# A change to a kernel

A Trainium2 kernel in raw Bass. Each change is traced through the code before it is run; then its result is given, and at the end why.

## The inputs

From the reference program:

~~~python
D_MODEL = 1024
BATCH = 1
SEQ = 2048
DEPTH = 1
DEC_BATCH = 8
DEC_SEQ = 8
PAST_LEN = 8192
PAGE_SIZE = 128
MIX_DIM = D_MODEL
SSD_D_INNER = MIX_DIM // 2
SSD_HEAD_DIM = 64
SSD_HEADS = SSD_D_INNER // SSD_HEAD_DIM
SSD_GROUPS = 2
SSD_HEADS_PER_GROUP = SSD_HEADS // SSD_GROUPS
D_STATE = 128
CONV_K = 4
CONV_DIM = SSD_D_INNER + 2 * SSD_GROUPS * D_STATE
CHUNK = 128
ATTN_DIM = MIX_DIM - SSD_D_INNER
ATTN_HEAD_DIM = 64
N_HEADS = ATTN_DIM // ATTN_HEAD_DIM
N_KV_HEADS = 2
Q_PER_KV = N_HEADS // N_KV_HEADS
KV_DIM = N_KV_HEADS * ATTN_HEAD_DIM
WINDOW = 128
N_BUCKETS = 32
MAX_EXACT = N_BUCKETS // 2
MAX_DISTANCE = 128
N_MEM = 256
CA_HEADS = 4
CA_HEAD_DIM = 128
CA_DIM = CA_HEADS * CA_HEAD_DIM
D_FF = -(-8 * D_MODEL // (3 * 256)) * 256
IN_DIM = SSD_D_INNER + CONV_DIM + SSD_HEADS + ATTN_DIM + 2 * KV_DIM
EPS = 1e-6
kernel_name = 'hymba_ssd_swa_sink_t5_xattn_step'
~~~

The reference program's inputs, by name, type and shape:

~~~text
x_prompt: float32 [1, 2048, 1024]
x_sample: float32 [8, 8, 1024]
mem_prompt: float32 [1, 256, 1024]
state_conv: float32 [1, 8, 3, 1024]
state_ssm: float32 [1, 8, 8, 64, 128]
cache_swa_k: float32 [1, 8, 128, 2, 64]
cache_swa_v: float32 [1, 8, 128, 2, 64]
cache_mem_k: float32 [1, 8, 256, 4, 128]
cache_mem_v: float32 [1, 8, 256, 4, 128]
rel_bias: float32 [32, 8]
g_mix: float32 [1, 1024]
w_in: float32 [1, 1024, 2312]
conv_w: float32 [1, 4, 1024]
conv_b: float32 [1, 1024]
dt_bias: float32 [1, 8]
a_log: float32 [1, 8]
d_skip: float32 [1, 8]
g_ssd_norm: float32 [1, 512]
sinks: float32 [1, 8]
w_out: float32 [1, 1024, 1024]
g_cross: float32 [1, 1024]
g_mem: float32 [1, 1024]
w_cq: float32 [1, 1024, 512]
w_ck: float32 [1, 1024, 512]
w_cv: float32 [1, 1024, 512]
w_co: float32 [1, 512, 1024]
g_ffn: float32 [1, 1024]
w_gate: float32 [1, 1024, 2816]
w_up: float32 [1, 1024, 2816]
w_down: float32 [1, 2816, 1024]
g_final: float32 [1024]
~~~

## The kernel

This version passes the check below. Parts that the changes do not touch are left out, as marked.

~~~python
from contextlib import ExitStack
from itertools import chain
import concourse.bass as bass
from concourse import mybir
F32 = mybir.dt.float32
F32R = mybir.dt.float32r
I32 = mybir.dt.int32
ALU = mybir.AluOpType
ACT = mybir.ActivationFunctionType
AX_X = mybir.AxisListType.X
P = 128
D = 1024
KT = D // P
SEQ = 2048
TB = 512
NBLK = SEQ // TB
C = TB // P
# ... lines 18 to 59 left out
def panel_order():
    order = [("I", 0, role) for role in FIRST]
    for b in range(NBLK):
        order += [("W", b, n) for n in range(KT)]
        if b + 1 < NBLK:
            order += [("I", b + 1, role) for role in WIN1]
        order += [("Q", b, n) for n in range(CH)]
        if b + 1 < NBLK:
            order += [("I", b + 1, role) for role in WIN2]
        order += [("O", b, n) for n in range(4)]
        if b + 1 < NBLK:
# ... lines 71 to 73 left out
def panel_parts(key, w_in, w_out, w_cq, w_co, w_gate, w_up, w_down):
    def cols(w, c, n=P):
        return w[:, c:c + n].rearrange("(k p) n -> p k n", p=P)
    stage, _, i = key
    if stage == "I":
        role, j = i
        if role == "q":
            return [(P, 0, 64, cols(w_in, COL_Q + 64 * j, 64)),
                    (P, 64, 64, cols(w_in, COL_Q + 256 + 64 * j, 64))], KT, 1
        c0 = {"k": COL_K, "v": COL_V, "x": COL_X, "z": COL_Z}[role] + j * P
        return [(P, 0, P, cols(w_in, c0))], KT, 1
    if stage == "W":
        c = slice(i * P, i * P + P)
# ... lines 87 to 89 left out
    if stage == "Q":
        return [(P, 0, P, cols(w_cq, i * P))], KT, 1
# ... lines 92 to 99 left out
    return [(P, 0, P, cols(w_gate if kind == "gate" else w_up, f * P))], KT, 1
# ... lines 101 to 114 left out
def rsqrt(dve, v, r, t):
    dve.tensor_scalar(r.bitcast(I32), v.bitcast(I32), 1, None, ALU.arith_shift_right)
    dve.drain()
    dve.tensor_scalar(r.bitcast(I32), r.bitcast(I32), -1.0, float(0x5F3759DF), ALU.mult, ALU.add)
    dve.drain()
    for _ in range(3):
        dve.scalar_tensor_tensor(t, r, -0.5, r, ALU.mult, ALU.mult)
        dve.drain()
        dve.tensor_tensor(t, t, v, ALU.mult)
        dve.drain()
        dve.scalar_tensor_tensor(r, t, 1.5, r, ALU.add, ALU.mult)
        dve.drain()
def build(nc, x_prompt, x_sample, mem_prompt, state_conv, state_ssm, cache_swa_k, cache_swa_v,
# ... lines 128 to 144 left out
    pos = {key: n for n, key in enumerate(order)}
# ... lines 146 to 150 left out
    LAST = pos[("F", NBLK - 1, ffn_steps()[0])]
# ... lines 152 to 156 left out
    for n, (parts, _, _) in enumerate(panels):
# ... lines 158 to 164 left out
    for n, (stage, b, i) in enumerate(order):
# ... lines 166 to 184 left out
    for b in range(NBLK):
# ... lines 186 to 192 left out
        use = [t for t in use if t[1] == "r" or b + 1 < NBLK]
        for j, (_, kind, i) in enumerate(use):
            x_tiles.append((kind, b + (kind == "n"), i))
            x_before.append(w0 + 4 if j < XR else min(w0 + use[j - XR][0] + (4 if b == 0 else 6), NPAN))
    x_index = {t: n for n, t in enumerate(x_tiles)}
    def x_uses(n):
        return 16 * (n // XR + 1)
    with ExitStack() as whole:
# ... lines 201 to 214 left out
        small = sb("small", [P, 12, 16])
# ... lines 216 to 337 left out
        rx = held("rx", [P, 3, 16])
        RB = diag[:]
        ssx = rx[:, 0, :]
# ... lines 341 to 451 left out
        with front as (blk, f):
# ... lines 453 to 513 left out
            def _(pool):
# ... lines 515 to 535 left out
                for b2 in range(2):
                    for t in range(TS):
                        rows = slice(b2 * 64 + t, b2 * 64 + t + 57, TS)
# ... lines 539 to 553 left out
            def _(act):
# ... lines 555 to 591 left out
                for j in range(QJ):
                    for v in range(KV):
                        r_ = slice(64 * v, 64 * v + 64)
# ... lines 595 to 661 left out
            def _(dve):
                def token_r(n):
# ... lines 664 to 666 left out
                    rsqrt(dve, nrmS[:, 1:2], nrmS[:, 2:3], nrmS[:, 3:4])
# ... lines 668 to 689 left out
                for bp in range(4):
                    for b2 in range(2):
                        c0 = (2 * bp + b2) * TS
                        rows = slice(64 * b2, 64 * b2 + 64)
# ... lines 694 to 745 left out
                for a in range(2):
                    ps = G[:, 3 + a, 0:2 * (WIN + S)].rearrange("p (c k) -> p c k", c=2)
                    cs2 = slice(2 * a, 2 * a + 2)
# ... lines 749 to 762 left out
                for bb in range(NB):
                    t = slice(bb * TS, bb * TS + TS)
# ... lines 765 to 805 left out
                rsqrt(dve, ssS[:, 1, :], ssS[:, 2, :], ssS[:, 3, :])
# ... lines 807 to 809 left out
                for v in range(KV):
                    r_ = slice(64 * v, 64 * v + 64)
# ... lines 812 to 859 left out
            def _(pe):
# ... lines 861 to 904 left out
                for bb in range(NB):
                    r = slice(64 * (bb % 2), 64 * (bb % 2) + 64)
# ... lines 907 to 959 left out
                for bb in range(NB):
                    r = slice(64 * (bb % 2), 64 * (bb % 2) + 64)
# ... lines 962 to 1023 left out
                for bb in range(NB):
                    r = slice(32 * (bb % 4), 32 * (bb % 4) + 32)
# ... lines 1026 to 1041 left out
                for g in range(2):
                    for b4 in range(4):
                        r = slice(32 * b4, 32 * b4 + 32)
# ... lines 1045 to 1060 left out
                        if h == CH - 1:
                            last.then_inc(f["wc"], 1)
                new_state(4, 6)
                pe.wait_ge(f["so_sb"], 4)
                turn_rows(3)
                new_state(6, NB)
                pe.wait_ge(f["x_sb"], 3)
                state_back(4, NB)
        names = ([f"w_in{r}" for r in range(XRAW)] + [f"xt_in{r}" for r in range(XR)]
                 + ["hi_ready", "lo_ready", "lin_out", "ev_A", "ev_D", "made", "consts",
                    "x0_in0", "x0_in1", "x0_in2", "x0_in3", "bias_in", "mem_in", "ssq", "mem_ok",
                    "slab_in0", "slab_in1", "slab_in2", "slab_in3", "piece", "piece_ev", "turned", "bias_ev", "xT0_out", "km_hi", "km_lo",
                    "x_in0", "x_in1", "x_sq", "x_t", "x_ev", "x_out0", "x_out1", "rx_ready", "r_out",
                    "rb_in", "km_in", "y_out0", "y_out1", "scratch_out",
                    "n1_t", "n1_h", "n1_l", "n2_h", "n2_l", "n3_t", "n3_h", "n3_l",
                    "sq_done", "sqsum_done", "tok", "diag_done", "rb", "rf", "gf", "y_t", "y_ev",
                    "cacc0", "x_silu", "z_silu", "k_hi", "q_hi", "cq_hi", "cq_lo",
                    "xs", "xmax", "xexp", "xprob", "xpt", "xptsb", "xo", "o_hi", "o_lo",
                    "hid_hi", "hid_lo",
                    "dt_p", "dt_sb", "v_t", "v_ev", "dt_t", "dt_r", "dt_e", "dt_u", "dt_l", "da", "rda", "cum", "ex",
                    "xtok", "btok", "diff", "E", "yoff", "xdd", "st", "M", "yd", "y_done", "ysq", "ynorm",
                    "yt", "yt_hi", "yt_lo",
                    "sc", "sc_free", "nmax", "prob", "pn", "pt", "ptsb", "pv_done", "att_hi", "att_lo",
                    "S_in", "S_row_in", "S_g", "S_hid", "S_y", "S_yt", "S_h", "S_sq", "S_out", "tail", "tail_sb", "tail_out"])
        stream = prompt.enter_context(ExitStack())
        s = {n: stream.enter_context(nc.semaphore("m_" + n)) for n in names}
        def x_chunk_in(sp, c):
            if c >= C + 2:
                sp.wait_ge(s["x_t"], c - 1)
                sp.wait_ge(s["x_sq"], c - 1)
            sp.dma_start(xin[:, c % 2, :], x_prompt[0, c * P:c * P + P, :]).then_inc(s[f"x_in{c % 2}"], 16)
        def x_chunk_out(sp, c):
# ... lines 1093 to 1099 stand in the diff
            act.wait_ge(s[f"x0_in{c}"] if c < C else s[f"x_in{c % 2}"], 16 if c < C else 16 * ((c - C) // 2 + 1))
            if c < C:
                src, junk = xin0[:, c, :], T2[:].rearrange("p a n -> p (a n)")
            else:
                if c >= C + 2:
                    act.wait_ge(s[f"x_out{c % 2}"], 16 * ((c - C) // 2))
                src, junk = xin[:, c % 2, :], xout[:, c % 2].rearrange("p i t -> p (i t)")
            act.activation(junk, src, ACT.Square, accum_out=ssx[:, c:c + 1]).then_inc(s["x_sq"], 1)
            act.drain()
            if c >= C:
                act.wait_ge(s["x_t"], c + 1)
                act.activation(xout[:, c % 2], L[:, 0:2, :].rearrange("p a (i t) -> p (a i) t", t=P), ACT.Copy)\
                   .then_inc(s["x_ev"], 1)
        def x_chunk_pe(pe, c):
            if c < C:
                pe.wait_ge(s[f"x0_in{c}"], 16)
                if c >= 2:
                    pe.wait_ge(s["x_ev"], c - 1)
                src, dst = xin0[:, c, :], G[:, 2 * (c % 2):2 * (c % 2) + 2, :]
            else:
                pe.wait_ge(s[f"x_in{c % 2}"], 16 * ((c - C) // 2 + 1))
                pe.wait_ge(s["x_ev"], c)
                src, dst = xin[:, c % 2, :], L[:, 0:2, :]
            for i in range(KT):
                last = pe.transpose(dst[:, i // 4, (i % 4) * P:(i % 4) * P + P], src[:, i * P:i * P + P], ident[:])
            last.then_inc(s["x_t"], 1)
        def x_chunk_dve(dve, c):
            dve.wait_ge(s["x_t"], c + 1)
# ... lines 1128 to 1139 stand in the diff
                  + [("V", h) for h in range(CH)] + [("kt", c) for c in range(2)])
        piece_index = {piece: n for n, piece in enumerate(PIECES)}
# ... lines 1142 to 1149 stand in the diff
                pe.matmul(G[:, 1 + i, :], flip[:], toep[:, 2 * i:2 * i + 2, :], start=True, stop=True)\
                  .then_inc(s["turned"], 1)
        def turn_bias_act(act):
            for i in range(4):
                act.wait_ge(s["turned"], i + 1)
                act.activation(bias[:, 2 * i:2 * i + 2, :], G[:, 1 + i, :].rearrange("p (h k) -> p h k", h=2), ACT.Copy)\
                   .then_inc(s["bias_ev"], 1)
        def piece_pe(pe, e):
            kind, i = e
            n = piece_index[e]
            out = G[:, 5, :]
            if n >= 1:
                pe.wait_ge(s["piece_ev"], n)
            if kind == "mn":
                if i == 0:
                    pe.wait_ge(s["mem_ok"], 2)
                for a in range(2):
                    for c in range(2):
                        last = pe.transpose(out[:, a * NMEM + c * P:a * NMEM + c * P + P],
                                            mem[:, c, (2 * i + a) * P:(2 * i + a) * P + P], ident[:])
            elif kind == "K":
                pe.wait_ge(s[f"slab_in{i}"], 16)
                for k in range(KT):
                    last = pe.matmul(out[:, 0:NMEM], slab[:, i, k, :], mnT[:, k, :], start=(k == 0), stop=(k == KT - 1))
            elif kind == "V":
                pe.wait_ge(s[f"slab_in{i}"], 32)
                for c in range(2):
                    for k in range(KT):
                        last = pe.matmul(out[:, c * P:c * P + P], mnT[:, k, c * P:c * P + P], slab[:, i, k, :],
                                         start=(k == 0), stop=(k == KT - 1))
            else:
                for h in range(CH):
# ... lines 1182 to 1200 left out
        def memory_norm(dve):
            dve.wait_ge(s["ssq"], 2)
            v, r, t = small[:, 1, 0:2], small[:, 2, 0:2], small[:, 3, 0:2]
            dve.tensor_scalar(v, small[:, 0, 0:2], 1.0 / D, EPS, ALU.mult, ALU.add)
            dve.drain()
            rsqrt(dve, v, r, t)
            for c in range(2):
                dve.tensor_scalar(mem[:, c, :], mem[:, c, :], r[:, c:c + 1], None, ALU.mult).then_inc(s["mem_ok"], 1)
        main = nc.Block(no_gpsimd_drain=True)
        with main as blk:
            STEPS = ffn_steps()
            down_index = {step[1:]: d for d, step in enumerate(step for step in STEPS if step[0] == "down")}
            def unit(b, u):
                return (u % 4, u // 4) if b == 0 else (u // 2, u % 2)
            BEATS = {("x", 0): 1, ("q", 2): 2, ("x", 1): 1, ("q", 3): 2, ("z", 0): 2, ("z", 1): 2}
            def n_slot(b, i):
                return i % XR if b == 0 else x_index[("n", b, i)] % XR
            def w_rhs(k):
                return (ym_h[:, k, :], ym_l[:, k, :]) if k < 4 else (q_h[:, k - 4, :], q_l[:, k - 4, :])
            @blk.sync
            def _(sp):
                def load_panel(n):
                    if n >= LAST + XRAW:
                        sp.wait_ge(s["lin_out"], first_out[n - XRAW + 1])
                    elif n >= LAST + RING:
                        sp.wait_ge(s["lo_ready"], LAST)
                    elif RING <= n < LAST:
                        sp.wait_ge(s["lo_ready"], n - RING + 1)
                    for dst, src in panel_dmas(raw_of(n), panels[n][0]):
                        sp.dma_start(dst, src).then_inc(s[f"w_in{raw_place(n)}"], 16)
                def load_x_tile(t):
                    kind, b, i = x_tiles[t]
                    if t >= XR:
                        kind0, b0, i0 = x_tiles[t - XR]
                        if kind0 == "n":
                            sp.wait_ge(s["n1_l"], KT * b0 + i0 + 1)
                        else:
                            sp.wait_ge(s["ev_D"], ev_count[out_of("W", b0, i0)])
                    sp.dma_start(xt[:, t % XR, :], xT_dram.ap()[:, i, b * TB:b * TB + TB])\
                      .then_inc(s[f"xt_in{t % XR}"], 16)
                def load_rb(b):
                    sp.wait_ge(s["r_out"], 16 * b)
                    sp.dma_start(RB, r_dram.ap()[b * TB:b * TB + TB].unsqueeze(0).to_broadcast([P, TB]))\
                      .then_inc(s["rb_in"], 16)
                def store_y(b, c):
                    sp.wait_ge(s["y_ev"], C * b + c + 1)
                    sp.dma_start(y_prompt[0, b * TB + c * P:b * TB + c * P + P, :], yout[:, c % 2, :])\
                      .then_inc(s[f"y_out{c % 2}"], 16)
                def load_slab(w, h):
                    sp.dma_start(slab[:, h], w[:, h * P:h * P + P].rearrange("(k p) n -> p k n", p=P))\
                      .then_inc(s[f"slab_in{h}"], 16)
                def value_slab(h):
                    sp.wait_ge(s["piece"], piece_index[("K", h)] + 1)
                    load_slab(w_cv, h)
                for c in range(C):
                    sp.dma_start(xin0[:, c, :], x_prompt[0, c * P:c * P + P, :]).then_inc(s[f"x0_in{c}"], 16)
                t = 0
                for n in range(NPAN):
                    if n == RING:
                        sp.dma_start(mem[:], mem_prompt[0].rearrange("(c p) d -> p c d", p=P)).then_inc(s["mem_in"], 16)
                        for h in range(CH):
                            load_slab(w_ck, h)
                        sp.dma_start(toep[:], bass.AP(tensor=bias_rows, offset=0,
                                                      ap=[[1, P], [RLEN, HS], [1, 2 * WIN]])).then_inc(s["bias_in"], 16)
                    for b in range(NBLK):
                        w0 = pos[("W", b, 0)]
                        if b == 0 and n == w0 + 4:
                            sp.wait_ge(s["piece"], piece_index[("V", CH - 1)] + 1)
                            x_chunk_in(sp, C)
                            for c in range(C, 4 * NBLK):
# ... lines 1271 to 1278 stand in the diff
                        if n == w0 + (4 if b == 0 else 3):
                            sp.wait_ge(s["att_lo"], 8 * (b + 1))
                            sp.wait_ge(s["ynorm"], b + 1)
                        if 1 <= b < NBLK - 1 and n == pos[("F", b - 1, STEPS[12])]:
                            sp.wait_ge(s["n3_l"], KT * b)
                            load_rb(b + 1)
                        if b >= 1 and n == w0 + 7:
                            store_y(b - 1, 0)
                            store_y(b - 1, 1)
                        if b >= 1 and n == w0 + 9:
                            store_y(b - 1, 2)
                            store_y(b - 1, 3)
                    if n in (10, 11, 12, 13):
                        value_slab(n - 10)
                    if n == 14:
                        sp.wait_ge(s["x_ev"], C)
                        sp.dma_start(xT_dram.ap()[:, :, 0:TB], xT0[:]).then_inc(s["xT0_out"], 16)
                    if n == 15:
                        sp.wait_ge(s["km_lo"], 1)
                        sp.dma_start(kmh_dram.ap(), kmh0[:].bitcast(F32).rearrange("p h m -> p (h m)"))\
                          .then_inc(s["scratch_out"], 16)
                        sp.dma_start(kml_dram.ap(), kml0[:].bitcast(F32).rearrange("p h m -> p (h m)"))\
                          .then_inc(s["scratch_out"], 16)
                    if n == 17:
                        sp.wait_ge(s["piece_ev"], piece_index[("V", CH - 1)] + 1)
                        sp.dma_start(vm_dram.ap(), vm0[:].rearrange("p c n -> p (c n)")).then_inc(s["scratch_out"], 16)
                        sp.dma_start(p_mem_v[0, 0].rearrange("(c p) h d -> p c (h d)", p=P), vm0[:])\
                          .then_inc(s["scratch_out"], 16)
                    if n == 18:
                        sp.wait_ge(s["piece_ev"], len(PIECES))
                        sp.dma_start(p_mem_k[0, 0].rearrange("(c p) h d -> p c (h d)", p=P), kmtok[:])\
                          .then_inc(s["scratch_out"], 16)
                    if n == LAST:
                        sp.wait_ge(s["lin_out"], out_of("W", NBLK - 1, KT - 1) + 1)
# ... lines 1313 to 1328 left out
                for c in range(C):
                    store_y(NBLK - 1, c)
# ... lines 1331 to 1333 left out
                sp.wait_ge(s["y_out0"], 16 * 2 * NBLK)
                sp.wait_ge(s["y_out1"], 16 * 2 * NBLK)
# ... lines 1336 to 1358 left out
            def _(act):
# ... lines 1360 to 1418 left out
                def first_window():
                    over = attention(0)
                    for n, role in enumerate(FIRST):
# ... lines 1422 to 1427 left out
                        beats = BEATS.get(role, 1) if n >= 4 else 0
                        if beats:
                            next(over)
                        for e in AT_SLOT.get(n, []):
# ... lines 1432 to 1516 left out
                                               ACT.Exp, bias=cs_[:, c % 2, 0, h:h + 1],
                                               accum_out=cs_[:, c % 2, 1, h:h + 1]).then_inc(s["xexp"], 1)
                        yield
                        if c >= 1:
                            act.wait_ge(s["xo"], C * b + c)
                            act.activation(cq_h[:, :, (c - 1) * P:c * P],
                                           bank(4).rearrange("p (h t) -> p h t", t=P), ACT.Copy).then_inc(s["o_hi"], 1)
                        yield
                def norm3_hi(b, i):
                    act.wait_ge(s["n3_t"], KT * b + i + 1)
                    act.activation(xa_h[:, i, :], T2[:, i % 2, :], ACT.Copy).then_inc(s["n3_h"], 1)
                def put_y(b, c):
                    act.wait_ge(s["y_t"], C * b + c + 1)
                    if c == 0:
                        act.wait_ge(s["rf"], b + 1)
                    n = 2 * b + c // 2
                    if n >= 1:
                        act.wait_ge(s[f"y_out{c % 2}"], 16 * n)
                    g0 = 2 * (c % 2)
                    act.activation(yout[:, c % 2, :], G[:, g0:g0 + 2, :].rearrange("p a n -> p (a n)"), ACT.Copy,
                                   scale=small[:, 4, c:c + 1]).then_inc(s["y_ev"], 1)
                for c in range(C):
                    x_chunk_act(act, c)
                for n in range(AHEAD):
                    round_panel(n)
                for i in range(KT):
                    norm1_hi(0, i)
                act.wait_ge(s["mem_in"], 16)
                for c in range(2):
                    act.activation(T2[:].rearrange("p a n -> p (a n)"), mem[:, c, :], ACT.Square,
                                   accum_out=small[:, 0, c:c + 1]).then_inc(s["ssq"], 1)
                    act.drain()
                first_window()
# ... lines 1550 to 1557 stand in the diff
                        round_panel(pos[("W", b, n)] + AHEAD)
                        if b == 0:
                            ready, ahead = [n], [n]
                        else:
                            ready = {0: [], 1: [], 2: [0, 1], 3: [2, 3]}.get(n, [n])
                            ahead = {0: [0], 1: [1, 2], 2: []}.get(n, [n])
                            if n in (1, 2):
                                put_y(b - 1, 2 * n - 2)
                                put_y(b - 1, 2 * n - 1)
                        for i in ready:
                            square(b, 0, i, out_of("W", b, i))
                            act.activation(xa_h[:, i, :], hT[:, i, :], ACT.Copy, scale=g_of(PV_CROSS, i))\
                               .then_inc(s["n2_h"], 1)
                        if more:
                            for i in ahead:
                                norm1_hi(b + 1, i)
                    if more:
                        window(b + 1, WIN1)
                    for n in range(CH):
                        round_panel(pos[("Q", b, n)] + AHEAD)
                        act.wait_ge(s["ev_D"], ev_count[out_of("Q", b, n)])
                        if n == 0 and b >= 1:
                            act.wait_ge(s["y_out0"], 32 * b)
                            act.wait_ge(s["y_out1"], 32 * b)
                        act.activation(cq_h[:, n, :], T2[:, n % 2, :], ACT.Copy).then_inc(s["cq_hi"], 1)
                    act.wait_ge(s["lin_out"], out_of("Q", b, CH - 1) + 1)
                    act.dma_start(km_h[:].bitcast(F32), kmh_dram.ap().rearrange("p (h m) -> p h m", h=CH)).then_inc(s["km_in"], 16)
                    act.dma_start(km_l[:].bitcast(F32), kml_dram.ap().rearrange("p (h m) -> p h m", h=CH)).then_inc(s["km_in"], 16)
                    act.dma_start(vm[:], vm_dram.ap().rearrange("p (c n) -> p c n", c=2)).then_inc(s["km_in"], 16)
                    over = cross(b)
                    if more:
                        window(b + 1, WIN2, over)
                    for _ in over:
# ... lines 1591 to 1615 left out
                    for p, step in enumerate(STEPS):
# ... lines 1617 to 1641 left out
                put_y(NBLK - 1, 0)
                put_y(NBLK - 1, 1)
                act.wait_ge(s["S_h"], 1)
                act.activation(youtS[:], hrowS[:], ACT.Square, accum_out=nrmF[:, 0:1]).then_inc(s["S_sq"], 1)
                put_y(NBLK - 1, 2)
                put_y(NBLK - 1, 3)
            @blk.vector
            def _(dve):
# ... lines 1650 to 1675 left out
                def token_rsqrt(b, j):
                    dve.wait_ge(s["tok"], 3 * b + j + 1)
                    v, r, t = small[:, 1, 0:C], small[:, 2, 0:C], small[:, 3, 0:C]
                    dve.tensor_scalar(v, G[:, 5, 0:C], 1.0 / D, EPS, ALU.mult, ALU.add)
                    dve.drain()
                    rsqrt(dve, v, r, t)
# ... lines 1682 to 1690 left out
                def in_slot(b, n, role):
# ... lines 1692 to 1713 left out
                    elif kind == "k":
# ... lines 1715 to 1717 left out
                        if b == NBLK - 1:
# ... lines 1719 to 1733 left out
                def first_window():
                    over = attention(0)
                    for n, role in enumerate(FIRST):
# ... lines 1737 to 1743 left out
                        for _ in range(BEATS.get(role, 1) if n >= 4 else 0):
# ... lines 1745 to 1750 left out
                def ssd(b):
# ... lines 1752 to 1787 left out
                    def decay_factor(c):
                        for out, part in ((rda_h, dah[:].bitcast(F32)), (rda_l, dal[:])):
                            last = dve.tensor_tensor(v3(out[:]), tri_le[:].unsqueeze(1).to_broadcast([P, HS, P]),
                                                     heads(part[:, c * HS:c * HS + HS], P), ALU.mult)
                        last.then_inc(s["rda"], 1)
                    decay_factor(0)
                    yield
                    yield
                    for c in range(C):
                        cc = C * b + c
                        hc = slice(c * HS, c * HS + HS)
                        dve.wait_ge(s["xtok"], cc + 1)
                        if c == 0:
                            dve.wait_ge(s["ex"], b + 1)
                        dve.tensor_tensor(v3(xdt[:]), v3(bank(0)), heads(dt[:, hc], HP), ALU.mult)
                        dve.tensor_tensor(v3(yD[:]), v3(bank(0)), heads(dsk[:], HP), ALU.mult)
                        dve.drain()
                        dve.tensor_tensor(v3(xdd[:]), v3(xdt[:]), heads(ex[:, CHN + c * HS:CHN + c * HS + HS], HP),
                                          ALU.mult).then_inc(s["xdd"], 1)
                        dve.wait_ge(s["btok"], cc + 1)
                        dve.tensor_tensor(cbm[:].rearrange("p (g q) -> p g q", g=2),
                                          bank(1)[:, 256:512].rearrange("p (g q) -> p g q", g=2),
                                          tri_le[:].unsqueeze(1).to_broadcast([P, 2, P]), ALU.mult)
                        dve.drain()
                        for g in range(2):
                            dve.wait_ge(s["E"], 2 * cc + g + 1)
                            part = rda[:, g * 512:g * 512 + 512].rearrange("p (h q) -> p h q", h=4)
                            last = dve.tensor_tensor(part, part, cbm[:, g * P:g * P + P].unsqueeze(1)
                                                     .to_broadcast([P, 4, P]), ALU.mult)
                        last.then_inc(s["M"], 1)
                        yield
                        dve.wait_ge(s["yoff"], cc + 1)
                        dve.tensor_tensor(v3(yac[:]), v3(bank(4)), heads(ex[:, hc], HP), ALU.mult)
                        dve.tensor_tensor(v3(state[:]), v3(state[:]),
                                          heads(ex[:, 2 * CHN + c * HS:2 * CHN + c * HS + HS], HP), ALU.mult)
                        dve.drain()
                        dve.tensor_tensor(yac[:], yac[:], yD[:], ALU.add)
                        dve.wait_ge(s["st"], cc + 1)
# ... lines 1826 to 1838 stand in the diff
                    dve.drain()
                    rsqrt(dve, ssg[:, 1, :], ssg[:, 2, :], ssg[:, 3, :])
                    for c in range(C):
                        for g in range(2):
                            yv = zs[:, 2 * g:2 * g + 2, c * P:c * P + P]
                            last = dve.tensor_scalar(yv, yv, ssg[:, 2, 2 * c + g:2 * c + g + 1], None, ALU.mult)
                    last.then_inc(s["ynorm"], 1)
                    yield
                    for i in range(4):
                        dve.wait_ge(s["yt_hi"], 4 * b + i + 1)
                        dve.scalar_tensor_tensor(ym_l[:, i, :], bank(i), g_of(PV_SSD, i), ym_h[:, i, :].bitcast(F32),
                                                 ALU.mult, ALU.subtract).then_inc(s["yt_lo"], 1)
                        if i % 2 == 1:
                            yield
                def attention(b):
                    vj = lambda t: t.rearrange("p (v j) -> p v j", v=KV)
                    for u in range(9):
                        st = sm[:, u % 3]
                        if u < 8:
                            uu = 8 * b + u
                            c, jp = unit(b, u)
                            hj = slice(2 * jp, 2 * jp + 2)
                            sc = SC[:, u % 2]
                            dve.wait_ge(s["sc"], uu + 1)
                            if u >= 2:
                                dve.wait_ge(s["pt"], uu - 1)
                            dve.tensor_tensor(sc.rearrange("p (v j) k -> p v j k", v=KV),
                                              G[:, 0:2, :].rearrange("p v (j k) -> p v j k", j=2),
                                              bias[:].rearrange("p (v j) k -> p v j k", v=KV)[:, :, hj, :], ALU.add)\
                               .then_inc(s["sc_free"], 1)
                            dve.wait_ge(s["sc_free"], uu + 1)
                            if b == 0 and c == 0:
                                dve.memset(sc[:, :, 0:WIN], NEG)
# ... lines 1872 to 1889 left out
                        if u >= 1:
# ... lines 1891 to 1893 left out
                            cols = slice(c * P, c * P + P)
                            dve.tensor_tensor(q_l[:, 2 * jp:2 * jp + 2, cols],
                                              bank(4)[:, (w % 2) * 256:(w % 2) * 256 + 256]
                                              .rearrange("p (j t) -> p j t", t=P),
                                              q_h[:, 2 * jp:2 * jp + 2, cols].bitcast(F32), ALU.subtract)\
                               .then_inc(s["att_lo"], 1)
                        yield
                def cross(b):
                    yield
                    yield
                    for c in range(C + 1):
                        w = C * b + c
                        if c < C:
                            dve.wait_ge(s["xs"], w + 1)
                            dve.tensor_reduce(cs_[:, c % 2, 0, :], G[:, 0:2, :].rearrange("p a (h m) -> p (a h) m", h=2),
                                              AX_X, ALU.max, negate=True).then_inc(s["xmax"], 1)
                        yield
                        if c < C:
                            dve.wait_ge(s["xexp"], CH * (w + 1))
                            dve.reciprocal(cs_[:, c % 2, 2, :], cs_[:, c % 2, 1, :])
                            dve.drain()
                            dve.tensor_tensor(PC[:, c % 2], PC[:, c % 2],
                                              cs_[:, c % 2, 2, :].unsqueeze(2).to_broadcast([P, CH, NMEM]), ALU.mult)\
                               .then_inc(s["xprob"], 1)
                        if c >= 1:
                            dve.wait_ge(s["o_hi"], w)
                            cols = slice((c - 1) * P, c * P)
                            dve.tensor_tensor(cq_l[:, :, cols], bank(4).rearrange("p (h t) -> p h t", t=P),
                                              cq_h[:, :, cols].bitcast(F32), ALU.subtract).then_inc(s["o_lo"], 1)
                        yield
                def norm3_t(b, i):
                    if i >= 2:
                        dve.wait_ge(s["n3_l"], KT * b + i - 1)
                    dve.scalar_tensor_tensor(T2[:, i % 2, :], hT[:, i, :], g_of(PV_FFN, i), RB, ALU.mult, ALU.mult)\
                       .then_inc(s["n3_t"], 1)
                def norm3_lo(b, i):
                    dve.wait_ge(s["n3_h"], KT * b + i + 1)
                    dve.tensor_tensor(xa_l[:, i, :], T2[:, i % 2, :], xa_h[:, i, :].bitcast(F32), ALU.subtract)\
                       .then_inc(s["n3_l"], 1)
                def final_gain(b, n):
                    dve.wait_ge(s["sq_done"], KT * (3 * b + 2) + n + 1)
                    dve.tensor_scalar(hT[:, n, :], hT[:, n, :], g_of(PV_FINAL, n), None, ALU.mult).then_inc(s["gf"], 1)
                def final_r(b):
                    token_rsqrt(b, 2)
# ... lines 1938 to 1944 stand in the diff
                    norm1_t(0, i)
                    if i >= 1:
                        norm1_lo(0, i - 1)
                norm1_lo(0, KT - 1)
                dve.tensor_copy(wdt16[:, :, 0:HS], wdt[:])
                dve.drain()
                dve.tensor_tensor(wdt16[:, :, HS:2 * HS], wdt[:], wdt16[:, :, 0:HS].bitcast(F32), ALU.subtract)
                dve.tensor_tensor(stack8[:], ident[0:2 * HS, 0:HS], ident[0:2 * HS, HS:2 * HS], ALU.add)
# ... lines 1953 to 1960 stand in the diff
                dve.wait_ge(s["scratch_out"], 80)
                for b in range(NBLK):
                    more = b + 1 < NBLK
                    if b >= 1:
                        final_r(b - 1)
                    for n in range(KT):
                        if b == 0:
                            ready, ahead = [n], [n]
                        else:
                            ready = {0: [], 1: [], 2: [0, 1], 3: [2, 3]}.get(n, [n])
                            ahead = {0: [0], 1: [1, 2], 2: []}.get(n, [n])
                        for i in ready:
                            o = out_of("W", b, i)
                            t = x_index[("r", b, i)]
                            dve.wait_ge(s[f"xt_in{t % XR}"], x_uses(t))
                            dve.wait_ge(s["lin_out"], o + 1)
                            if b >= 1 and i == 0:
                                dve.wait_ge(s["y_t"], C * b)
                            dve.tensor_tensor(hT[:, i, :], bank(bank_of[o]), xt[:, t % XR, :], ALU.add)\
                               .then_inc(s["ev_D"], 1)
                            if i >= 1:
                                sum_squares(b, 0, i - 1)
                        if more:
                            for i in ahead:
                                norm1_t(b + 1, i)
                        for i in ready:
                            dve.wait_ge(s["n2_h"], KT * b + i + 1)
                            dve.scalar_tensor_tensor(xa_l[:, i, :], hT[:, i, :], g_of(PV_CROSS, i),
                                                     xa_h[:, i, :].bitcast(F32), ALU.mult, ALU.subtract)\
                               .then_inc(s["n2_l"], 1)
                        if more:
                            for i in ahead:
# ... lines 1993 to 2048 left out
                    for p, step in enumerate(STEPS):
# ... lines 2050 to 2095 left out
                final_r(NBLK - 1)
# ... lines 2097 to 2099 left out
                rsqrt(dve, nrmF[:, 1:2], nrmF[:, 2:3], nrmF[:, 3:4])
# ... lines 2101 to 2103 left out
            def _(pe):
# ... lines 2105 to 2154 left out
                def ssd(b):
# ... lines 2156 to 2165 left out
                    for i, left in enumerate((tri_le, tri_gt[:].bitcast(F32), ones)):
# ... lines 2167 to 2169 left out
                    for c in range(C):
                        cc = C * b + c
                        t = slice(c * P, c * P + P)
# ... lines 2173 to 2221 left out
                def attention(b):
# ... lines 2223 to 2227 left out
                    for u in range(9):
# ... lines 2229 to 2239 left out
                        if u < 8:
# ... lines 2241 to 2245 left out
                            for jj in range(2):
                                for part in range(3):
                                    for v in range(KV):
                                        r = slice(64 * v, 64 * v + 64)
# ... lines 2250 to 2313 left out
                        last = pe.transpose(G[0:3, 2 if second else 3, i * P:i * P + P], carry[:, j, :], ident[:])
                    last.then_inc(s["tail"], 1)
                    if second:
                        pe.transpose(G[:, 3, 0:P], klast[:], ident[:]).then_inc(s["tail"], 1)
                def turn_y(b, c):
                    pe.wait_ge(s["gf"], KT * (b + 1))
                    if c >= 2:
                        pe.wait_ge(s["y_ev"], C * b + c - 1)
                    for i in range(KT):
                        last = pe.transpose(G[:, 2 * (c % 2) + i // 4, (i % 4) * P:(i % 4) * P + P],
                                            hT[:, i, c * P:c * P + P], ident[:])
                    last.then_inc(s["y_t"], 1)
                for c in range(C):
                    x_chunk_pe(pe, c)
                norm_rows(0, -1)
                pe.wait_ge(s["consts"], 1)
                over = attention(0)
                for n, role in enumerate(FIRST):
                    project(0, role)
                    if n == 2:
                        turn_bias_pe(pe)
                        values(0)
                    beats = BEATS.get(role, 1) if n >= 4 else 0
                    if beats:
                        next(over)
                    for e in AT_SLOT.get(n, []):
                        piece_pe(pe, e)
                    if beats == 2:
                        next(over)
                assert next(over, "done") == "done"
                pe.wait_ge(s["att_lo"], 8)
                pe.wait_ge(s["piece_ev"], len(PIECES))
                dt_project(0)
# ... lines 2347 to 2354 stand in the diff
                    pe.wait_ge(s["yt_lo"], 4 * (b + 1))
                    pe.wait_ge(s["att_lo"], 8 * (b + 1))
                    for n in range(KT):
                        multiply(pos[("W", b, n)], w_rhs)
                        if b >= 1:
                            if n == 0:
                                token_sums(b - 1, 2)
                            elif n in (1, 2):
                                turn_y(b - 1, 2 * n - 2)
                                turn_y(b - 1, 2 * n - 1)
                    if more:
                        project(b + 1, WIN1[0])
                    token_sums(b, 0)
                    for n in range(CH):
                        first = (lambda k: pe.wait_ge(s["n2_l"], KT * b + k + 1)) if n == 0 else None
                        multiply(pos[("Q", b, n)], a_rhs, first)
                        if n == 0:
                            norm_rows(b, 0)
                    over = cross(b)
                    if more:
                        for role in WIN2:
                            project(b + 1, role)
                            next(over, None)
                    for _ in over:
                        pass
                    pe.wait_ge(s["o_lo"], C * (b + 1))
                    for n in range(4):
                        multiply(pos[("O", b, n)], o_rhs)
                    if more:
                        project(b + 1, ("v", 0))
                    token_sums(b, 1)
                    if more:
# ... lines 2387 to 2394 left out
                    for p, step in enumerate(STEPS):
# ... lines 2396 to 2434 left out
                token_sums(NBLK - 1, 2)
                for c in range(C):
                    turn_y(NBLK - 1, c)
# ... lines 2438 to 2463 left out
def kernel(**inputs):
# ... lines 2465 to 2476 left out
    for i, shape in enumerate(_OUTS):
# ... lines 2478 to 2481 left out
~~~

## The check

Each version is built for the chip and then run in the instruction-level simulator with its race detector on. The run must end, and the outputs must be finite and agree with the reference within bounds. A version can fail by a data race, a semaphore race, a deadlock, NaN or inf, wrong values, a read of memory that it has not written, or a refusal by the build. The simulator fills memory that was never written with NaN and refuses most reads of bytes that still belong to an earlier tile.

## Change 1, to the kernel above

~~~diff
--- before.py
+++ after.py
@@ -1093,7 +1093,7 @@
             sp.wait_ge(s["x_ev"], c + 1)
             sp.dma_start(xT_dram.ap()[:, :, c * P:c * P + P], xout[:, c % 2]).then_inc(s[f"x_out{c % 2}"], 16)
         def r_out(sp, g):
-            sp.wait_ge(s["rx_ready"], g)
+            sp.wait_ge(s["rx_ready"], 1)
             sp.dma_start(r_dram.ap()[g * TB:g * TB + TB].rearrange("(c p) -> p c", p=P), rx[:, 0, 4 * g:4 * g + 4],
                          allow_slow_non_contiguous=True).then_inc(s["r_out"], 16)
         def x_chunk_act(act, c):
@@ -1128,12 +1128,12 @@
             dve.tensor_copy(xT0[:, :, c * P:c * P + P],
                             G[:, 2 * (c % 2):2 * (c % 2) + 2, :].rearrange("p a (i t) -> p (a i) t", t=P))\
                .then_inc(s["x_ev"], 1)
-        def r_group(dve, g):
-            dve.wait_ge(s["x_sq"], 4 * g + 4)
-            cols = slice(4 * g, 4 * g + 4)
+        def r_group(dve, g, end):
+            dve.wait_ge(s["x_sq"], 4 * end)
+            cols, w = slice(4 * g, 4 * end), 4 * (end - g)
             dve.tensor_scalar(rx[:, 2, cols], ssx[:, cols], 1.0 / D, EPS, ALU.mult, ALU.add)
             dve.drain()
-            rsqrt(dve, rx[:, 2, cols], rx[:, 1, cols], small[:, 7, 0:4])
+            rsqrt(dve, rx[:, 2, cols], rx[:, 1, cols], small[:, 7, 0:w])
             if g >= 1:
                 dve.tensor_copy(rx[:, 0, cols], rx[:, 1, cols]).then_inc(s["rx_ready"], 1)
         PIECES = ([("mn", i) for i in range(4)] + [("K", h) for h in range(CH)]
@@ -1142,8 +1142,8 @@
         AT_SLOT = {3: PIECES[0:2]}
         for i, piece in enumerate(PIECES[2:]):
             AT_SLOT[4 + i] = [piece]
-        SSD_BEATS = 19
-        CHUNK_AT = {beat: C + i for i, beat in enumerate((0, 1, 2, 4, 5, 7, 8, 10, 11, 13, 14, 16))}
+        PE_CHUNKS = {0: [4], 1: [5], 2: [6], 6: [7, 8], 9: [9, 10], 12: [11, 12], 15: [13, 14, 15]}
+        ACT_CHUNKS = {0: [4], 1: [5], 2: [6], 5: [7, 8], 8: [9, 10], 11: [11, 12], 15: [13, 14, 15]}
         def turn_bias_pe(pe):
             pe.wait_ge(s["bias_in"], 16)
             for i in range(4):
@@ -1271,8 +1271,8 @@
                                 if c + 1 < 4 * NBLK:
                                     x_chunk_in(sp, c + 1)
                                 x_chunk_out(sp, c)
-                                if c % 4 == 3:
-                                    r_out(sp, c // 4)
+                            for g in range(1, NBLK):
+                                r_out(sp, g)
                             sp.wait_ge(s["x_out0"], 16 * (2 * NBLK - 2))
                             sp.wait_ge(s["x_out1"], 16 * (2 * NBLK - 2))
                             load_rb(1)
@@ -1550,8 +1550,8 @@
                 act.wait_ge(s["scratch_out"], 80)
                 dt_rows(0)
                 for beat, _ in enumerate(ssd(0)):
-                    if beat in CHUNK_AT:
-                        x_chunk_act(act, CHUNK_AT[beat])
+                    for c in ACT_CHUNKS.get(beat, []):
+                        x_chunk_act(act, c)
                 for b in range(NBLK):
                     more = b + 1 < NBLK
                     for n in range(KT):
@@ -1826,13 +1826,13 @@
                         dve.tensor_tensor(state[:], state[:], bank(5), ALU.add)
                         yield
                         dve.wait_ge(s["yd"], cc + 1)
-                        if c + 1 < C:
-                            decay_factor(c + 1)
                         dve.drain()
                         dve.tensor_tensor(yac[:], yac[:], bank(0), ALU.add)
                         dve.drain()
                         dve.tensor_tensor(zs[:, :, c * P:c * P + P], yac[:].rearrange("p (i n) -> p i n", n=P),
                                           bank(1).rearrange("p (i n) -> p i n", n=P), ALU.mult).then_inc(s["y_done"], 1)
+                        if c + 1 < C:
+                            decay_factor(c + 1)
                         yield
                     dve.wait_ge(s["ysq"], 8 * (b + 1))
                     dve.tensor_scalar(ssg[:, 1, :], ssg[:, 0, :], 1.0 / 256, EPS, ALU.mult, ALU.add)
@@ -1938,7 +1938,7 @@
                     dve.tensor_copy(small[:, 4, 0:C], small[:, 2, 0:C]).then_inc(s["rf"], 1)
                 for c in range(C):
                     x_chunk_dve(dve, c)
-                r_group(dve, 0)
+                r_group(dve, 0, 1)
                 diagonal(rx[:, 1, 0:C])
                 row_back(0, -1)
                 for i in range(KT):
@@ -1953,8 +1953,8 @@
                 dve.wait_ge(s["consts"], 1)
                 first_window()
                 for beat, _ in enumerate(ssd(0)):
-                    if CHUNK_AT.get(beat, 0) % 4 == 3:
-                        r_group(dve, CHUNK_AT[beat] // 4)
+                    if beat == 16:
+                        r_group(dve, 1, NBLK)
                 dve.wait_ge(s["xT0_out"], 16)
                 dve.wait_ge(s["x_out0"], 16 * (2 * NBLK - 2))
                 dve.wait_ge(s["x_out1"], 16 * (2 * NBLK - 2))
@@ -2347,8 +2347,8 @@
                 for beat, _ in enumerate(ssd(0)):
                     if beat == 0:
                         pe.wait_ge(s["ev_A"], ev_count[out_of("I", 0, FIRST[-1])])
-                    if beat in CHUNK_AT:
-                        x_chunk_pe(pe, CHUNK_AT[beat])
+                    for c in PE_CHUNKS.get(beat, []):
+                        x_chunk_pe(pe, c)
                 pe.wait_ge(s["x_ev"], 4 * NBLK)
                 for b in range(NBLK):
                     more = b + 1 < NBLK
~~~

### Trace

1. Hunks in order.
- `r_out`: the wait on `rx_ready` becomes the constant 1. It guards a DMA from `rx[:, 0, ...]` to `r_dram`.
- `r_group(dve, g, end)`: columns `4*g:4*end`, scratch `small[:, 7, 0:w]`, wait `x_sq >= 4*end`.
- `SSD_BEATS` and `CHUNK_AT` are removed; `PE_CHUNKS` and `ACT_CHUNKS` are added.
- Sync queue: the three `r_out` calls come after the loop over chunks.
- ACT and PE: several chunks at one beat, touching `L[:, 0:2]`, `xin`, `xout`, `x_t`, `x_ev`, `x_sq`.
- DVE `ssd`: `decay_factor(c + 1)` moves behind the `y_done` product.
- DVE: `r_group(dve, 0, 1)` early, and one `r_group(dve, 1, NBLK)` at beat 16.

2. Shapes of `r_group`. For (0, 1): `cols` = 0:4, w = 4, wait 4. For (1, 4): `cols` = 4:16, w = 12, wait 16. `rx` is [P, 3, 16] and `small` is [P, 12, 16], so `small[:, 7, 0:12]` stays within row 7. The three operands of `rsqrt` are each 12 wide. All are SBUF operands of VectorE and start at the same partition.

3. Does the `rx_ready` constant still cover all three stores? Only the call with g = 1 passes `if g >= 1`, so there is one increment in the program, from a copy of columns 4:16. `r_out(1)`, `r_out(2)` and `r_out(3)` read 4:8, 8:12 and 12:16, all written by that copy. A wait for 2 would hang; the new text asks for 1. `rsqrt` ends in `dve.drain()`, so the copy reads finished values.

4. The copy overwrites `rx[:, 0, 4:16]`, which is `ssx`. ACT writes those cells with `accum_out=ssx[:, c:c + 1]` and increments `x_sq`. The wait for 16 needs all sixteen squares, so nothing is left to write there. `r_group(0, 1)` touches columns 0:4 while ACT may write column 4 onward; those are disjoint bytes.

5. Chunk lists. PE: 4 | 5 | 6 | 7,8 | 9,10 | 11,12 | 13,14,15. ACT has the same order. All twelve chunks appear once, ascending, so `x_t` and `x_ev` still count up to 16 and `pe.wait_ge(s["x_ev"], 4 * NBLK)` can be met.

6. Pairs inside one beat: can `L` be overwritten early? PE chunk 8 waits `x_ev >= 8`, which ACT gives after copying chunk 7 from `L`. ACT chunk 7 waits `x_t >= 8`, which PE chunk 7 gives. The two alternate, and no two engines touch the banks of `L` together through these lines.

7. Sync-queue supply for the triple. Loading chunk 14 (`x_chunk_in(sp, 14)`) waits `x_t >= 13` and `x_sq >= 13`, meaning chunk 12 is done. Loading 15 waits for 14 in both, meaning chunk 13. `x_chunk_out(13)` waits `x_ev >= 14`. ACT chunk 15 waits `x_out1 >= 16 * 5`; odd chunks 5, 7, 9, 11, 13 give exactly 80. PE chunk 15 waits `x_in1 >= 96`; odd loads 5 to 15 are six. The first trip, chunk 6 on ACT, waits `x_out0 >= 16`, given by chunk 4. No circle.

8. Do the differing beats of PE and ACT lock? The DVE generator has 2 + 12 + 3 = 17 printed yields; the removed `SSD_BEATS = 19` suggests two more in lines 1752 to 1787. Then chunk c has beats 4+3c (M), 5+3c (state), 6+3c (`y_done`), and `ynorm` is beat 16. ACT stops after its beat 5 for chunk 7 until PE has passed its beat 6. The DVE half of that path is: beat 4 waits `E`, beat 5 waits `yoff` and `st`, beat 6 waits `yd`. Only `E`, `btok` and, for the first chunk, `ex` appear to be ACT work, all waited for at beat 4. So ACT standing at 5, 8 or 11 would not hold back DVE at 6, 9 or 12. The PE and ACT bodies of `ssd` are left out (2156 to 2221 and within 1432 to 1516), so whether PE beat 6 needs ACT beat 6 cannot be read; the printed lines show no such need.

9. The last beats. ACT and PE both take 13 to 15 at beat 15. DVE beat 16 waits `ysq >= 8` before `ynorm`, then `r_group` waits `x_sq >= 16`. PE at 15 needs at most DVE through beat 15, since `yt_hi` and `yt_lo` belong to 17 and 18. ACT needs `y_done` from DVE beat 15 at most. DVE waits last, and nobody printed waits on its beat 17 before finishing chunk 15.

10. `decay_factor` moved. It writes `rda_h` and `rda_l` for the next chunk. The old place was after `dve.wait_ge(s["yd"], cc + 1)`, and the new place is still after it, so whatever PE read before `yd` is finished. Its inputs `dah`, `dal`, `tri_le` are not written by the `y_done` lines. `y_done` depends on `yd` alone, so delaying `rda` cannot hold up its own supplier: PE gives `yd`, DVE gives `y_done`, then `rda`. The old drain after it served the `yac` sum; the new order still has `dve.drain()` between writing and reading `yac`. The next chunk's in-place work on `rda` waits `E`, which follows the PE reading of the decay factors. Increments of `rda` stay one per chunk.

11. Suspicion on `r_out`: three DMAs now go out back to back, and `load_rb(1)` waits `r_out >= 16`. The Trainium skill, on DMA semaphores, warns that two DMAs in flight sharing one semaphore can meet an intermediate count with mixed increments. Was that closed before? The old text issued the same three DMAs before `load_rb(1)`, each behind its count of `rx_ready` from DVE, and nothing waited on `r_out` between them. The absence of a wait on `r_out` between the stores is therefore the same in both; what changes is the spacing in time. With 16 reached by mixed parts, the read of `r_dram[TB:2*TB]` could be early. This stays open as a hardware hazard. Whether the race detector reports it turns on how it orders DMAs of one queue, which is not printed.

12. Correction to step 11's weight: the old text already let the third store be pending at that wait, so a detector working on order alone would have objected there too. A detector that looks at what is in flight could still object now. The chance is moderate, not certain.

13. Removed names: `CHUNK_AT` had uses in three printed loops, all replaced. A use of `SSD_BEATS` in left-out lines cannot be excluded; no printed line uses it.

14. Weighing. Counts, shapes, buffer reuse and the chunk hand-offs close. Two risks remain: the shared `r_out` count and the unseen PE beat 6 against ACT beat 5. The riskiest new access is the store of `rx[:, 0, 12:16]` under `rx_ready >= 1`, closed by the single copy over 4:16 behind `x_sq >= 16`. The forecast is a pass, with a semaphore race as the nearest alternative.

Verdict before the run: it passes the check (chance of passing: 70 in 100).

### Result

The version failed with a semaphore race.

~~~text
SemaphoreRace: SP (I-1512) waits for semaphore $211 m_r_out >= 16, which can be met by SP (I-1504) (incremented it to 16) and also by SP (I-1508) (incremented it to 48): on hardware the wait may pass after either.
~~~

## Why change 1 failed

Another version passed the same check. Against the failing version:

~~~diff
--- before.py
+++ after.py
@@ -1239,7 +1239,7 @@
                     sp.dma_start(xt[:, t % XR, :], xT_dram.ap()[:, i, b * TB:b * TB + TB])\
                       .then_inc(s[f"xt_in{t % XR}"], 16)
                 def load_rb(b):
-                    sp.wait_ge(s["r_out"], 16 * b)
+                    sp.wait_ge(s["r_out"], 16 * (NBLK - 1))
                     sp.dma_start(RB, r_dram.ap()[b * TB:b * TB + TB].unsqueeze(0).to_broadcast([P, TB]))\
                       .then_inc(s["rb_in"], 16)
                 def store_y(b, c):
~~~

The message points to the rule: a wait races when it can be met by an increment it did not count that is ordered neither after the wait nor after the increments it counted. Each call of `r_out(sp, g)` issues one store that adds 16 to `r_out`; the three calls make a total of 48. With `for g in range(1, NBLK)` and the wait on `rx_ready` cut to 1, all three leave the sync queue back to back. `load_rb(1)` then waits `16 * b` = 16. The waits on `x_out0` and `x_out1` between them concern chunk stores that were issued ahead of all three. So I-1504 (to 16) or I-1508 (to 48) can meet I-1512's wait.

In the passing kernel the same wait stood. There `r_out(2)` and `r_out(3)` needed `rx_ready` 2 and 3, which `r_group` gave at later beats, with chunk traffic between.

The repair, `16 * (NBLK - 1)` = 48, is every increment there is, so it passes only when all three have landed: a cure. On a chip the result could be wrong: the Trainium skill's page on DMA says engines finish independently, so 16 can mix increments of several stores while part of `r_dram[TB:2*TB]` is stale. That harm is not run.

The trace in hindsight. Step 11 reached the exact wait and the mixed counts, but its words "is therefore the same in both; what changes is the spacing in time" missed that the order on the queue changed too: `r_out(1)` and `r_out(2)` no longer stand ahead of chunk stores that the sync queue waits for. Step 12 then discounted it: "the old text already let the third store be pending at that wait, so a detector working on order alone would have objected there too". That did not separate one late store from three. If the first two have landed, `r_out` is already 32 and a pending third cannot fill a wait for 16. With three in flight it can. Step 3 treated the old `rx_ready >= g` only as data readiness, and no step asked what the old place of `r_out(1)` and `r_out(2)`, ahead of later chunk stores, had ordered. The printed `load_rb` wait of 16 against a total of 48, right after an unbroken loop of three stores, would have shown it. Step 14 ranked this only as the nearest alternative, and wrongly named the store of `rx[:, 0, 12:16]` as the riskiest access instead of the read in `load_rb(1)`. The other risk named there, PE beat 6 against ACT beat 5, did not arise in the repaired version, whose run ended and passed.

To carry over. When a change moves DMAs that share one semaphore to be issued back to back, compare each wait with the total of all increments in flight; a wait below it, such as 16 of 48, does not say which DMA landed unless the increments it does not count are ordered after the wait or after the ones it counts.
